# A change to a kernel

A Trainium2 kernel in Tile. Each change is traced through the code before it is run; then its result is given, and at the end why.

## The inputs

From the reference program:

~~~python
D_MODEL = 1024
BATCH = 1
SEQ = 2048
DEPTH = 1
N_HEADS = 16
HEAD_DIM = D_MODEL // N_HEADS
N_MIXERS = 2
CHUNK = 64
LEFT_CHUNKS = 8
BAND = (LEFT_CHUNKS + 1) * CHUNK
REL_CLIP = 128
N_REL = (CHUNK - 1) + REL_CLIP + 1
Q_BLOCK = 128
D_FF = int(math.ceil(D_MODEL * 8 / 3 / 256) * 256)
N_A_LAYERS = (DEPTH + N_MIXERS - 1) // N_MIXERS
RMS_EPS = 1e-6
kernel_name = "hybrid_chunkattn_stickbreak_trunk"
_drawn_inputs = setup_inputs
def setup_inputs(seed: int = 0) -> dict:
    key = jax.random.key(seed)
    ks = jax.random.split(key, 12)
    d, f = D_MODEL, D_FF
    nrm = lambda k, shape, fan: jax.random.normal(k, shape, jnp.float32) * (fan ** -0.5)
    gain = lambda k: 1.0 + 0.02 * jax.random.normal(k, (DEPTH, d), jnp.float32)
    return {
        "x": jax.random.normal(ks[0], (BATCH, SEQ, d), jnp.float32),
        "g_pre_mix": gain(ks[1]),
        "g_post_mix": gain(ks[2]),
        "w_qkv": nrm(ks[3], (DEPTH, d, 3 * d), d),
        "w_o": nrm(ks[4], (DEPTH, d, d), d),
        "rel_bias": 0.5 * jax.random.normal(ks[5], (N_A_LAYERS, N_HEADS, N_REL), jnp.float32),
        "g_pre_ffn": gain(ks[6]),
        "g_post_ffn": gain(ks[7]),
        "w_gate": nrm(ks[8], (DEPTH, d, f), d),
        "w_up": nrm(ks[9], (DEPTH, d, f), d),
        "w_down": nrm(ks[10], (DEPTH, f, d), f),
    }
def setup_inputs(seed=0):
    import zlib
    import numpy as np
    out = dict(_drawn_inputs(seed))
    spreads = {}
    factors = {'g_post_mix': 3.414, 'g_pre_ffn': 3.305, 'g_post_ffn': 4.957}
    for name, (base, spread) in spreads.items():
        noise = np.random.default_rng([zlib.crc32(name.encode()), seed]).standard_normal(out[name].shape)
        drawn = base * np.exp(spread * noise) if base else spread * noise
        out[name] = __import__('jax').numpy.asarray(drawn.astype(out[name].dtype))
    for name, factor in factors.items():
        out[name] = (out[name] * factor).astype(out[name].dtype)
    return out
~~~

## The kernel

This version passes the check below. Parts that the changes do not touch are left out, as marked.

~~~python
from collections import deque
from contextlib import ExitStack
import concourse.bass as bass
import concourse.tile as tile
from concourse import mybir
from concourse._compat import with_exitstack
from concourse.masks import make_identity
F32 = mybir.dt.float32
F32R = mybir.dt.float32r
AF = mybir.ActivationFunctionType
ALU = mybir.AluOpType
PSUM = bass.MemoryType.PSUM
DRAM = bass.MemoryType.DRAM
P = 128
D = 1024
SEQ = 2048
# ... lines 17 to 19 left out
KT = D // P
HALF = 512
GROUP = 2 * HALF
NG = SEQ // GROUP
NF = DFF // P
# ... lines 25 to 29 left out
BLOCKS = ("B11", "B21", "T1", "T2", "B22", "T3", "T4")
FACTOR = {"B11": "A11", "B21": "A12", "T1": "S1", "T2": "S2", "B22": "S4", "T3": "S3", "T4": "A22"}
BLOCK_AT = {"A11": 0, "A21": 1, "A22": 2, "A12": 3}
C512 = 0.216
# ... lines 34 to 48 left out
):
    nc = tc.nc
    pe, act, dve, pool, sp = nc.tensor, nc.scalar, nc.vector, nc.gpsimd, nc.sync
    const = ctx.enter_context(tc.tile_pool(name="const", bufs=1))
    dram = ctx.enter_context(tc.tile_pool(name="dram", bufs=1, space=DRAM))
    wp = ctx.enter_context(tc.tile_pool(name="wp", bufs=2))
    hp = ctx.enter_context(tc.tile_pool(name="hp", bufs=2))
    xp = ctx.enter_context(tc.tile_pool(name="xp", bufs=2))
    ps = ctx.enter_context(tc.tile_pool(name="ps", bufs=2, space=PSUM))
# ... lines 58 to 64 left out
    sp.dma_start(gt, gains)
    PRE_MIX, POST_MIX, PRE_FFN, POST_FFN = range(4)
    x1_d = [dram.tile([P, KT, HALF], F32, name=f"x1_{i}") for i in range(2 * NG)]
    attn_d = [[dram.tile([P, HALF], F32, name=f"attn_{p}_{i}") for p in range(NPAIR)] for i in range(2 * NG)]
    khist_d = [[dram.tile([P, 2, HALF], F32, name=f"kh_{p}_{g}") for p in range(NPAIR)] for g in range(NG - 1)]
    vhist_d = [[dram.tile([P, 4, 256], F32, name=f"vh_{j}_{g}") for j in range(NPAIR // 2)] for g in range(NG - 1)]
    y_d = [dram.tile([P, KT, HALF], F32, name=f"y_{i}") for i in range(2)]
    a_d = [{n: dram.tile([P, NF // 2, HALF], F32, name=f"a{n}_{g}") for n in BLOCKS} for g in range(NG)]
# ... lines 73 to 76 left out
    with tc.tile_pool(name="extp", bufs=1) as extp:
        ext = extp.tile([NH, EXT], F32, name="ext")
        dve.memset(ext, 0.0)
        sp.dma_start(ext[:, 64 : 64 + N_REL], rel_bias)
# ... lines 81 to 83 left out
        )
        sp.dma_start(ext_d, ext)
    plan, roomy = [], set()
    for g in range(NG):
        plan += [w_a[n] for n in range(3 * NPAIR // 2)]
        plan += [w_o[c] for c in range(4)] * 2
        if g == 0:
            roomy |= set(range(len(plan) - 6, len(plan) + 2))
    ready = []
    def w_tile(name):
        return tuple(wp.tile([P, 1024], F32R, tag=t, name=f"{t}_{name}", bufs=4) for t in ("whi", "wlo"))
    def split_part(hi, lo, raw):
        act.activation(hi, raw, AF.Copy)
        dve.tensor_tensor(lo, raw, hi.bitcast(F32), op=ALU.subtract)
    def fetch():
        n = len(ready)
        if n == len(plan):
            return
        tiles = [w_tile(f"{n}_{c}") for c in range(2)]
        raw = None
        if n in roomy:
            raw = phase["ap"].tile([P, 4 * HALF], F32, tag="q", name=f"raw_{n}", bufs=2)
            sp.dma_start(raw, plan[n])
# ... lines 107 to 121 stand in the diff
            self.tiles = tiles
        def part(self, which, k, c):
            n = (k % 4) * 256
            return self.tiles[k // 4][which][:, n + c.start : n + c.stop]
        def hi(self, k, c=slice(0, 256)):
            return self.part(0, k, c)
        def lo(self, k, c=slice(0, 256)):
            return self.part(1, k, c)
    def take(ahead=True):
        n = taken[0]
        taken[0] += 1
        if len(ready) == n:
            fetch()
        if ahead:
            fetch()
        return Slab(ready[n])
    def dense_bank(n, wide=False):
        if "psf" in phase and n % 2:
            return phase["psf"].tile([P, HALF], F32, tag="pd", name="mm", bufs=6)
        if wide and n % 2:
            return phase["psa"].tile([P, 4, P], F32, tag="tt", name="mm", bufs=2).rearrange("p a b -> p (a b)")
        return ps.tile([P, HALF], F32, tag="mm", name="mm")
    def products(pt, a_hi, a_lo, b_hi, b_lo, first, last, go_on=False):
        pe.matmul(pt, a_hi, b_hi, start=first, stop=False, skip_group_check=go_on)
        pe.matmul(pt, a_hi, b_lo, start=False, stop=False, skip_group_check=go_on)
        pe.matmul(pt, a_lo, b_hi, start=False, stop=last, skip_group_check=go_on)
    later = deque()
    credit = [0.0]
    def tick(w):
        credit[0] += w
        while later and credit[0] >= later[0][0]:
            cost, step = later.popleft()
            credit[0] -= cost
            step()
        if not later:
            credit[0] = 0.0
    def drain():
        while later:
            later.popleft()[1]()
    def pause(w):
        return [(w, lambda: None)]
    turn = [0]
    def scratch(name):
        n = turn[0] % 9
        if "fp" in phase:
            turn[0] += 1
        if "fp" in phase and n >= 4:
            return phase["fp"].tile([P, HALF], F32, tag="tmp", name=name, bufs=5)
        return xp.tile([P, 640], F32, tag="sc", name=name, bufs=4)
    def narrow(name):
        return scratch(name)[:, :HALF]
# ... lines 173 to 176 left out
    def add_square(src, total, first, eng=dve, sq=None):
        if first:
            act.activation(total, src, AF.Square)
            return
        if sq is None:
            sq = scratch("sq")[:, : src.shape[-1]]
        act.activation(sq, src, AF.Square)
        eng.tensor_tensor(total, total, sq, op=ALU.add)
    def rstd_steps(total, dst, wait=8.0, keep=None, bank=None):
        nb = total.shape[-1] // P
        bank = bank or norm_bank
        r = {}
        def by_token():
            pt = bank("pssq")
            for b in range(nb):
                pe.matmul(pt[:, 0, b : b + 1], total[:, b * P : b * P + P], ones[:, 0:1], start=True, stop=True)
            m = const.tile([P, 4], F32, tag="ms", name="ms", bufs=2)
            dve.tensor_scalar(m[:, :nb], pt[:, 0, :nb], 1.0 / D, EPS, op0=ALU.mult, op1=ALU.add)
            r[0] = const.tile([P, 4], F32, tag="rs", name="rs", bufs=2) if keep is None else keep
            pool.tensor_tensor(r[0][:, :nb], m[:, :nb], neg_half.to_broadcast([P, nb]), op=ALU.pow)
        return [(1.0, by_token)] + pause(wait) + [(1.0, lambda: spread(r[0], dst, bank))]
    def norm_bank(name):
        return ps.tile([P, 4, P], F32, tag="mm", name=name)
    def spread(r, dst, bank=norm_bank):
# ... lines 201 to 205 left out
    class Prep:
# ... lines 207 to 213 left out
        def load(self, w=1.6):
            def one(k):
                def go():
                    if k == 0:
                        self.buffer()
                    sp.dma_start(self.t[:, k, :], self.src[:, k, :])
                    add_square(self.t[:, k, :], self.total, k == 0)
                return w, go
            return [one(k) for k in range(KT)]
        def rstd(self, wait=8.0, bank=None):
            return [(0.0, lambda: later.extendleft(reversed(rstd_steps(self.total, self.r, wait, bank=bank))))]
# ... lines 225 to 243 left out
        def split(self, w=1.0, odd=None):
            def one(k):
                def go():
                    if k == 0:
                        self.ht = Cols(self.s)
                        hts[self.s] = self.ht
                    h = self.t[:, k, :]
                    split(self.ht.hi(k), self.ht.lo(k), h, odd if odd and k % 2 else dve)
                    self.done.add(k)
                return w, go
            return [one(k) for k in range(KT)]
    def split(hi, lo, src, eng=dve):
        act.activation(hi, src, AF.Copy)
        eng.tensor_tensor(lo, src, hi.bitcast(F32), op=ALU.subtract)
    def hb_tile(n, dtype=F32R, shape=(2, 4, HALF)):
        n_ht[0] += 1
        pool_ = hp if n < 4 else phase["fp"]
        return pool_.tile([P, *shape], dtype, tag=f"hb{n}", name=f"hb{n}_{n_ht[0]}", bufs=1)
    class Cols:
        def __init__(self, s):
            self.tiles = [hb_tile(2 * s), hb_tile(2 * s + 1)]
        def hi(self, k, c=slice(0, HALF)):
            return self.tiles[k // 4][:, 0, k % 4, c]
        def lo(self, k, c=slice(0, HALF)):
            return self.tiles[k // 4][:, 1, k % 4, c]
    class Post:
        def __init__(self, y, total, gain, res, dst):
            self.y, self.total, self.gain, self.res, self.dst = y, total, gain, res, dst
        def square(self, dt, src, sq=None):
# ... lines 273 to 275 left out
        def rstd(self, wait=8.0):
            return rstd_steps(self.total, self.total, wait)
        def finish(self, w, share):
            def one(dt):
                def go():
                    y, io = self.y[dt], self.res[:, dt, :]
                    dve.scalar_tensor_tensor(
                        y, y, gt[:, self.gain, dt : dt + 1], self.total, op0=ALU.mult, op1=ALU.mult
                    )
                    (dve if dt % 4 < share else pool).tensor_tensor(io, io, y, op=ALU.add)
                    if dt % 2:
                        sp.dma_start(self.dst[:, dt - 1 : dt + 1, :], self.res[:, dt - 1 : dt + 1, :])
                return w, go
            return [one(dt) for dt in range(KT)]
# ... lines 290 to 304 left out
    phase = {}
# ... lines 306 to 311 left out
        sp.dma_start(t, bass.AP(tensor=e.tensor, offset=e.offset, ap=[[1, P], [1, 640]]))
# ... lines 313 to 348 left out
    def keep_qk(g, s, p, which, t):
# ... lines 350 to 360 left out
        here = slice((s + 1) * HALF, (s + 2) * HALF)
# ... lines 362 to 372 left out
    class Attend:
# ... lines 374 to 378 left out
        def blocks(self, ib):
# ... lines 380 to 382 left out
        def scores(self, ib):
# ... lines 384 to 388 left out
            cols = slice(ib * P, ib * P + P)
# ... lines 390 to 396 left out
            for h in range(2):
                c0 = cuts[h][0]
# ... lines 399 to 402 left out
            for h in range(2):
                c0 = cuts[h][0]
# ... lines 405 to 421 left out
        def transposed(self, ib, fill):
# ... lines 423 to 425 left out
            cols = slice(ib * P, ib * P + P)
            sc = [self.sc.pop((ib, h)) for h in range(2)]
            blocks = self.blocks(ib)
            for h in range(2):
                part = blocks[:4]
# ... lines 431 to 433 left out
                dst = self.pT[:, h, 0 : len(part), cols]
# ... lines 435 to 445 left out
        def output(self):
# ... lines 447 to 450 left out
            terms = [(0, cur, 0, 0, HALF)]
# ... lines 452 to 479 left out
    def o_half(g, s, beside, at):
        while (g, s) not in ats:
            yield None
        src = ats[g, s]
# ... lines 484 to 486 left out
        tag, per, bufs = (("k", 6, 2), ("v", 2, 5))[s]
# ... lines 488 to 491 left out
        def total():
# ... lines 493 to 496 left out
        if not last:
            sums, sq = total()
            post = Post(y, sums, POST_MIX, x[i], x1_d[i])
            posts[g, s] = post
        def part(pt, dt, ks):
            c = slice((dt % 2) * P, (dt % 2) * P + P)
            for k in ks:
                products(
                    pt, w.hi(k, c), w.lo(k, c), src.hi(k), src.lo(k), k == 0, k == KT - 1
                )
                yield 3 * C512
        for d2 in range(KT // 2):
# ... lines 509 to 511 left out
            pts = {}
            for dt in (2 * d2, 2 * d2 + 1):
                if dt == at:
                    while ("pv", g, 1, NPAIR - 1) not in said:
                        yield None
                    if last and s == 0:
                        drain()
# ... lines 519 to 521 left out
                if d2 == 0 and s == 0:
                    if dt == 0:
                        for n in range(2):
                            pts[n] = ps.tile([P, HALF], F32, tag="mm", name="py")
# ... lines 526 to 546 left out
    class Blocks:
# ... lines 548 to 552 left out
        def sums(self, w):
            steps = []
            for t in range(2):
                def one(k, t=t):
                    if k == 0:
                        self.total = nrm_tile("total")
                    c = io("sum")
                    sp.dma_start(c, self.src[t][:, k, :])
                    add_square(c, self.total, k == 0)
                steps += [(w, lambda k=k, one=one: one(k)) for k in range(KT)]
                steps.append((3.0, lambda t=t: rstd_steps(self.total, None, keep=self.r[t])[0][1]()))
            return steps
# ... lines 565 to 567 left out
                row = phase["fp"].tile([P, HALF], F32, tag="tot", name="row", bufs=2)
# ... lines 569 to 576 left out
        def put(self, name, k, src):
# ... lines 578 to 580 left out
        def first(self, w):
            steps, c = [], {}
            def load(k):
                if k == 0:
                    t = xp.tile([P, 10 * HALF], F32, tag="big", name="sums", bufs=1)
                    self.wait = t.rearrange("p (k c) -> p k c", k=10)
                c[k] = [io("b11"), io("b12"), io("b22")]
                for dst, t, kk in zip(c[k], (0, 1, 1), (k, k, k + 4)):
                    self.column(dst, t, kk)
                self.column(self.wait[:, 4 + k, :], 0, k + 4)
            def sums(k):
                b11, b12, b22 = c[k]
                t3, t4 = self.wait[:, k, :], self.wait[:, 4 + k, :]
                dve.tensor_tensor(t3, b22, b12, op=ALU.subtract)
                dve.tensor_tensor(b12, b12, b11, op=ALU.subtract)
                dve.tensor_tensor(b22, b22, b12, op=ALU.subtract)
                dve.tensor_tensor(t4, t4, b22, op=ALU.subtract)
            def put(k):
                for name, src in zip(("B11", "T1", "T2"), c.pop(k)):
                    self.put(name, k, src)
            for k in range(4):
                steps += [(w, lambda k=k, f=f: f(k)) for f in (load, sums, put)]
            return steps
        def all(self, w):
            steps, c = [], {}
            def load(k):
                c[k] = [io("b11"), io("b12"), io("b22"), narrow("b21")]
                for dst, t, kk in zip(c[k], (0, 1, 1, 0), (k, k, k + 4, k + 4)):
                    self.column(dst, t, kk)
            def one(k):
                b11, b12, b22, b21 = c[k]
                for name, src in (("B11", b11), ("B22", b22), ("B21", b21)):
                    self.put(name, k, src)
            def two(k):
                b11, b12, b22, b21 = c[k]
                t3 = narrow("t3")
                dve.tensor_tensor(t3, b22, b12, op=ALU.subtract)
                dve.tensor_tensor(b12, b12, b11, op=ALU.subtract)
                self.put("T3", k, t3)
                self.put("T1", k, b12)
            def three(k):
# ... lines 622 to 624 left out
                self.put("T2", k, b22)
                self.put("T4", k, b21)
            for k in range(4):
                steps += [(w, lambda k=k, f=f: f(k)) for f in (load, one, two, three)]
            return steps
        def second(self, w):
            def one(k, name, t):
                c = io("b2")
                self.column(c, t, k + 4)
                self.put(name, k, c)
            return [(w, lambda k=k, n=n, t=t: one(k, n, t)) for n, t in (("B21", 0), ("B22", 1)) for k in range(4)]
        def third(self, w):
            return [
                (w, lambda k=k, n=n, at=at: self.put(n, k, self.wait[:, at + k, :]))
                for n, at in (("T3", 0), ("T4", 4))
                for k in range(4)
            ]
    NC = NF // 2
    def weight_sums(src, dst):
        t = {}
        def load(n):
            t[n] = phase["ap"].tile(list(src[n].shape), F32, tag="ws", name=f"ws_{n}", bufs=4)
            sp.dma_start(t[n], src[n])
        def add(out_, a, b, op):
            dve.tensor_tensor(t[out_], t[a], t[b], op=op)
        sums = (
# ... lines 651 to 658 stand in the diff
    def gate_up_sums(c):
        return weight_sums({n: w_gu[c, BLOCK_AT[n]] for n in BLOCK_AT}, {n: sum_gu[n][:, c, :] for n in sum_gu})
    def down_sums(c):
        def at(t):
            return t[:, c, :] if c == 0 else t[:, c : c + 2, :].rearrange("p a b -> p (a b)")
        return weight_sums({n: at(w_d[BLOCK_AT[n]]) for n in BLOCK_AT}, {n: at(sum_d[n]) for n in sum_d})
    stream, loaded, made, used = [], [], [], [0]
    def ffn_ahead(u):
        while len(loaded) < len(stream) and len(loaded) <= u + stream[len(loaded)][2]:
            loaded.append(stream[len(loaded)][0]())
        while len(made) < len(loaded) and len(made) <= u + stream[len(made)][3]:
            made.append(stream[len(made)][1](loaded[len(made)]))
    def ffn_take():
        ffn_ahead(used[0])
        used[0] += 1
        return made[used[0] - 1]
    def gate_up_stream(c, n):
        a = FACTOR[n]
        def load():
            raw = phase["fp"].tile([P, 1024], F32, tag="w4", name="raw4", bufs=4)
            sp.dma_start(raw, w_gu[c, BLOCK_AT[a]] if a in BLOCK_AT else sum_gu[a][:, c, :])
            return raw
        def make(raw):
            w = w_tile(f"gu{c}_{n}")
# ... lines 683 to 716 stand in the diff
        big = xp.tile([P, 10, HALF], F32, tag="big", name="terms", bufs=1)
        def product(pts, name, first, after):
            hi, lo = ffn_take()
            for i in range(2):
                for k in range(4):
                    c = slice(i * HALF + k * P, i * HALF + k * P + P)
                    products(
                        pts[i], hi[:, c], lo[:, c], b.t[name][:, 0, k, :], b.t[name][:, 1, k, :],
                        first and k == 0, k == 3, not first,
                    )
                    yield 3 * C512
                after(i)
        def finish(gate, up):
            dve.tensor_tensor(gate, gate, up, op=ALU.mult)
        for c in range(NC):
            p1, p5, u2 = ([big[:, 3 * n + c % 2, :], big[:, 3 * n + 2, :]] for n in range(3))
            t = {}
            def copy(pts, dst):
                return lambda i: act.activation(dst[i], pts[i], AF.Copy)
            def put(n):
                sp.dma_start(a_d[g][n][:, c, :], t[n])
            def c11(i):
                if i == 0:
                    t["B11"] = narrow("b11")
                    act.activation(t["B11"], pa[0], AF.Silu)
                else:
                    finish(t["B11"], pa[1])
                    put("B11")
            def u(i):
                dve.tensor_tensor(u2[i], pb[i], p1[i], op=ALU.add)
                dve.tensor_tensor(p5[i], p5[i], p1[i], op=ALU.add)
            def closing(pts, terms, then):
                def go(i):
                    dve.tensor_tensor(terms[i], pts[i], terms[i], op=ALU.add)
                    if i == 0:
                        act.activation(terms[0], terms[0], AF.Silu)
                    else:
                        finish(*terms)
                        then(terms[0])
                return go
            def sub(n, a, b_, to=None):
                t[n] = narrow(n) if to is None else to
                dve.tensor_tensor(t[n], a, b_, op=ALU.subtract)
            def c12(x_):
                t["B12"] = x_
                sub("T1", x_, t["B11"])
                put("T1")
            def c22(x_):
                t["B22"] = x_
                put("B22")
                sub("T3", x_, t["B12"], t["B12"])
                put("T3")
                sub("T2", x_, t["T1"])
                put("T2")
            def c21(x_):
                t["B21"] = x_
                put("B21")
                sub("T4", x_, t["T2"])
                put("T4")
            pa = [bank("pa") for _ in range(2)]
            yield from product(pa, "B11", True, copy(pa, p1))
            yield from product(pa, "B21", False, c11)
            pc = [bank("pc") for _ in range(2)]
            yield from product(pc, "T1", True, copy(pc, p5))
            pb = [bank("pb") for _ in range(2)]
            yield from product(pb, "T2", True, u)
            yield from product(pc, "B22", False, closing(pc, u2, c12))
# ... lines 784 to 854 stand in the diff
        def sums(self, w):
            def one(dt):
                if dt == 0:
                    self.total = nrm_tile("total")
                c = io("y")
                sp.dma_start(c, self.y[:, dt, :])
                add_square(c, self.total, dt == 0)
            return [(w, lambda dt=dt: one(dt)) for dt in range(KT)]
        def rstd(self, wait):
            return [(0.0, lambda: later.extendleft(reversed(rstd_steps(self.total, self.total, wait))))]
        def write(self, w):
            def one(dt):
                y, res = io("y"), io("res")
                sp.dma_start(y, self.y[:, dt, :])
                sp.dma_start(res, self.res[:, dt, :])
                dve.scalar_tensor_tensor(
                    y, y, gt[:, self.gain, dt : dt + 1], self.total, op0=ALU.mult, op1=ALU.mult
                )
                dve.tensor_tensor(y, res, y, op=ALU.add)
                sp.dma_start(self.dst[:, dt, :], y)
            return [(w, lambda dt=dt: one(dt)) for dt in range(KT)]
    def begin(weights):
        ap = phase["ap"]
        a, b = heads
        u = Cols(0)
        stage = hb_tile(2, F32, (KT, HALF))
        raw = hb_tile(3, F32, (KT * HALF,))
        for n in range(2):
            ready.append([w_tile(f"{n}_{c}") for c in range(2)])
# ... lines 884 to 886 left out
        for k in range(KT):
            if k % 2 == 0:
                s = slice(k * 256, k * 256 + 512)
                sp.dma_start(raw[:, s], plan[0][:, s])
                to = ready[0][k // 4]
                part = slice(k % 4 * 256, k % 4 * 256 + 512)
                split_part(to[0][:, part], to[1][:, part], raw[:, s])
            h = stage[:, k, :]
            sp.dma_start(h, x[0][:, k, :])
            act.activation(u.hi(k), h, AF.Copy, scale=g_[:, k : k + 1])
            dve.scalar_tensor_tensor(
                u.lo(k), h, g_[:, k : k + 1], u.hi(k).bitcast(F32), op0=ALU.mult, op1=ALU.subtract
            )
        total = xp.tile([P, HALF], F32, tag="io", name="total_0", bufs=3)
        for k in range(KT):
            add_square(stage[:, k, :], total, k == 0, pool)
        for c in range(2):
            s = slice(c * 1024, c * 1024 + 1024)
            part = raw[:, 2048 + c * 1024 : 3072 + c * 1024]
            sp.dma_start(part, plan[1][:, s])
            split_part(*ready[1][c], part)
        for k in range(KT):
            sp.dma_start(second.t[:, k, :], x[1][:, k, :])
# ... lines 910 to 913 left out
        pts = []
        for which in range(2):
            pt = ps.tile([P, HALF], F32, tag="mm", name="pqk")
            c = slice(which * P, which * P + P)
            for k in range(KT):
                products(pt, qw.hi(k, c), qw.lo(k, c), u.hi(k), u.lo(k), k == 0, k == KT - 1)
                yield 3 * C512
            pts.append(pt)
        def bank(name):
            return phase["psa"].tile([P, 4, P], F32, tag="po", name=name, bufs=1)
        def square(k):
            return 0.4, lambda: add_square(second.t[:, k, :], second.total, k == 0)
        later.extend(pause(1.5) + rstd_steps(total, rstd, 4.0, keep=r, bank=bank))
        later.extend([square(k) for k in range(KT)] + second.rstd(4.0, bank))
        both = zip(second.norm(), second.split(odd=pool))
        later.extend((0.2, step) for pair in both for _, step in pair)
        v = ap.tile([P, 4, 256], F32, tag="v", name="v_0", bufs=5)
        for t2 in range(2):
            pt = phase["psa"].tile([P, 2, 256], F32, tag="tt", name="pv_", bufs=2)
            for n in range(2):
                c = slice((2 * t2 + n) * P, (2 * t2 + n) * P + P)
                for k in range(KT):
                    products(pt[:, n, :], u.hi(k, c), u.lo(k, c), vw.hi(k), vw.lo(k), k == 0, k == KT - 1)
                    yield 3 * C256
            for n in range(2):
                m = 2 * t2 + n
                act.activation(v[:, m, :], pt[:, n, :], AF.Copy, scale=r[:, m : m + 1])
        vs[0, 0, 0] = v
        ts = []
        for which in range(2):
            t = xp.tile([P, HALF], F32, tag="io", name="t", bufs=3)
            dve.scalar_tensor_tensor(t, pts[which], (0.125, 1.0)[which], rstd, op0=ALU.mult, op1=ALU.mult)
            ts.append(t)
        drain()
        for which in range(2):
            keep_qk(0, 0, 0, which, ts[which])
        weights.extend((qw, vw))
        again = Prep(0, x[0], PRE_MIX)
        again.r = rstd
        later.extend(again.load_only() + again.norm() + again.split())
    def dense():
        halves = [slice(0, HALF), slice(HALF, GROUP)]
        for g in range(NG):
            for p in range(NPAIR):
                if p > 0:
                    qw = take()
                else:
                    if g == 0:
                        weights = []
                        yield from begin(weights)
                        qw, vw = weights
                    else:
                        qw, vw = take(ahead=False), take(ahead=False)
                        last = posts[g - 1, 1]
                        sp1 = preps[1].split()
                        near = last.rstd()
                        later.extend(sp1[:4] + near[:1] + sp1[4:] + near[2:] + last.write(0.7))
                        yield from qk_job(g, 0, 0, qw)
                        drain()
                        yield from v_job(g, 0, 0, vw)
                    said.add(("qk", g, 0, 0))
                    if g > 0:
                        said.add(("start", g))
                    yield from qk_job(g, 1, 0, qw)
                    said.add(("qk", g, 1, 0))
                    fetch()
                    yield from v_job(g, 1, 0, vw)
                    if g == 0:
# ... lines 982 to 994 stand in the diff
                if p % 2 == 0:
                    vw = take()
                    for s in range(2):
                        yield from v_job(g, s, p // 2, vw)
            n = 2 * (g + 1)
            if g == NG - 1:
                yield from o_half(g, 0, blocks[0].spreads() + pause(1.0) + blocks[0].first(2.5), 4)
                drain()
                yield from o_half(g, 1, blocks[0].second(3.0), 0)
                drain()
                break
            preps = [Prep(s, x[n + s], PRE_MIX) for s in range(2)]
            yield from o_half(
                g, 0, preps[0].load(w=1.5) + pause(3.0) + preps[0].rstd() + pause(1.0) + preps[0].norm(), 4
            )
            drain()
            load, write = preps[1].load(w=2.0), posts[g, 0].write(2.0)
            yield from o_half(
                g, 1,
                preps[0].split(1.2) + load[:3] + posts[g, 0].rstd() + load[3:] + write[:5] + preps[1].rstd()
                + write[5:] + preps[1].norm(),
                0,
            )
            drain()
        for step in blocks[0].third(0.0):
            step[1]()
        for g in range(NG):
            i = 2 * g
            if g == 0:
                later.extend(pause(56.0))
                for t in range(2):
                    late = Late(y_d[t], POST_MIX, x[2 + t], x1_d[2 + t])
                    later.extend(late.sums(6.0) + late.rstd(6.0) + late.write(10.0))
                later.extend(blocks[1].sums(8.0) + blocks[1].spreads())
            else:
                for late in halves:
                    later.extend(late.sums(6.0) + late.rstd(6.0) + late.write(10.0))
            yield from gate_up(g, blocks[g])
            drain()
# ... lines 1034 to 1040 stand in the diff
                yield from down(g, spill)
                drain()
                continue
# ... lines 1044 to 1072 stand in the diff
        phase["fp"] = stack_f.enter_context(tc.tile_pool(name="fp", bufs=2))
        phase["psf"] = stack_f.enter_context(tc.tile_pool(name="psf", bufs=2, space=PSUM))
    said = set()
    posts = {}
# ... lines 1077 to 1087 stand in the diff
    def fill(t):
        owed[0] += t
        while owed[0] > 0:
            c = next(work)
            if c is None:
                owed[0] = 0.0
                return
            spent[0] += c
            owed[0] -= c
            tick(c / (3 * C512))
    def until(key):
        while key not in said:
            c = next(work)
            assert c is not None, key
            spent[0] += c
            owed[0] -= c
            tick(c / (3 * C512))
    for g in range(NG):
        until(("start", g))
        spent[0] = owed[0] = 0.0
        jobs = [Attend(g, i % 2, i // 2) for i in range(2 * NPAIR)]
        due, total = [], 0.0
        for p in range(NPAIR):
# ... lines 1111 to 1114 left out
            for kind, s in seq:
                total += QK_COST if kind == "qk" else V_COST
                i = 2 * p + s
                due.append((4 * i - 1.4 if kind == "qk" else 4 * i + 4, total))
# ... lines 1119 to 1141 left out
    for c in work:
        tick(c / (3 * C512))
    drain()
    stack_f.close()
_INS = ["x", "gains", "w_a", "w_o", "rel_bias", "w_gu", "w_d"]
def _layout(inputs):
    import numpy as np
    a = {k: np.asarray(v) for k, v in inputs.items()}
    def rows(w):
        return np.transpose(w.reshape(-1, P, w.shape[1]), (1, 0, 2))
# ... lines 1152 to 1173 left out
def kernel(**inputs):
# ... lines 1175 to 1180 left out
    for name in _INS:
        v = np.ascontiguousarray(laid[name])
        arrays[f"in_{name}"] = v
        args.append(nc.dram_tensor(f"in_{name}", v.shape, mybir.dt.from_np(v.dtype), kind="ExternalInput").ap())
# ... lines 1185 to 1190 left out
~~~

## The check

Each version is built for the chip and then run in the instruction-level simulator with its race detector on. The run must end, and the outputs must be finite and agree with the reference within bounds. A version can fail by a data race, a semaphore race, a deadlock, NaN or inf, wrong values, a read of memory that it has not written, or a refusal by the build. The simulator fills memory that was never written with NaN and refuses most reads of bytes that still belong to an earlier tile. Tile gives a tile its slot at its first write; tiles of one tag take their slots in the order in which the code first writes them, while other ready work may be reordered; a deadlock over slots is found when the kernel is built.

## Change 1, to the kernel above

~~~diff
--- before.py
+++ after.py
@@ -107,15 +107,21 @@
         for c in range(2):
             here = slice(c * 1024, c * 1024 + 1024)
             if n in roomy:
-                part = raw[:, here]
+                part, ins = raw[:, here], None
             else:
                 if "fp" in phase:
                     part = phase["fp"].tile([P, 1024], F32, tag="w4", name=f"raw_{n}_{c}", bufs=4)
                 else:
                     part = wp.tile([P, 1024], F32, tag="raw", name=f"raw_{n}_{c}", bufs=1)
-                sp.dma_start(part, plan[n][:, here])
+                ins = sp.dma_start(part, plan[n][:, here])
             split_part(*tiles[c], part)
         ready.append(tiles)
+        if units and n in UNIT_AT:
+            with tc.issue_after(ins.ins):
+                for _, step in units.popleft():
+                    step()
+    UNIT_AT = set(range(2, 12)) | set(range(22, 32))
+    units = deque()
     taken = [0]
     class Slab:
         def __init__(self, tiles):
@@ -651,8 +657,8 @@
             ("A22", "A21", "A22", ALU.add), ("A21", "A11", "A21", ALU.subtract),
             ("A11", "A22", "A11", ALU.subtract), ("A12", "A12", "A11", ALU.subtract),
         )
-        steps = [(0.5, lambda n=n: load(n)) for n in ("A11", "A21", "A22", "A12")] + pause(6.0)
-        steps += [(2.0, lambda a=a: add(*a)) for a in sums] + pause(4.0)
+        steps = [(0.5, lambda n=n: load(n)) for n in ("A11", "A21", "A22", "A12")]
+        steps += [(2.0, lambda a=a: add(*a)) for a in sums]
         for n, at in (("S1", "A22"), ("S3", "A21"), ("S2", "A11"), ("S4", "A12")):
             steps.append((0.5, lambda n=n, at=at: sp.dma_start(dst[n], t[at])))
         return steps
@@ -683,34 +689,22 @@
             split_part(*w, raw)
             return w
         return load, make, 4, 3
-    odd = [0]
-    def down_stream(g, n, cs, c0, cols):
+    def down_stream(g, n, c):
         a = FACTOR[n]
-        m = len(cs) * HALF
         def load():
-            odd[0] += 1
-            if odd[0] % 2:
-                raw = phase["fp"].tile([P, 1024], F32, tag="rawx", name="raw_x", bufs=1)
-            else:
-                raw = wp.tile([P, 1024], F32, tag="raw", name="raw_d", bufs=1)
+            raw, cols = narrow("raw_d"), narrow("raw_a")
             src = w_d[BLOCK_AT[a]] if a in BLOCK_AT else sum_d[a]
-            sp.dma_start(raw[:, :m], src[:, cs[0] : cs[0] + len(cs), :].rearrange("p a b -> p (a b)"))
-            cols_ = []
-            for c in cs:
-                cols_.append(narrow("raw_a")[:, :cols])
-                sp.dma_start(cols_[-1], a_d[g][n][:, c, c0 : c0 + cols])
-            return raw, cols_
+            sp.dma_start(raw, src[:, c, :])
+            sp.dma_start(cols, a_d[g][n][:, c, :])
+            return raw, cols
         def make(got):
-            raw, cols_ = got
-            w = w_tile(f"d{g}_{n}_{cs[0]}_{c0}")
-            split_part(w[0][:, :m], w[1][:, :m], raw[:, :m])
-            acts = []
-            for r in cols_:
-                t = phase["fp"].tile([P, 2, HALF], F32R, tag="w4", name="a", bufs=4)
-                split(t[:, 0, :cols], t[:, 1, :cols], r)
-                acts.append(t)
-            return w, acts
-        return load, make, 2, 1
+            raw, cols = got
+            hi, lo = (t[:, :HALF] for t in w_tile(f"d{g}_{n}_{c}"))
+            split_part(hi, lo, raw)
+            t = phase["fp"].tile([P, 2, HALF], F32R, tag="w4", name="a", bufs=4)
+            split(t[:, 0, :], t[:, 1, :], cols)
+            return hi, lo, t
+        return load, make, 4, 3
     def bank(name):
         return phase["psf"].tile([P, HALF], F32, tag="pd", name=name, bufs=6)
     def gate_up(g, b):
@@ -784,71 +778,86 @@
             yield from product(pb, "T3", False, closing(pb, p5, c22))
             yield from product(pb, "T4", False, closing(pb, p1, c21))
     def down_order(g):
-        chunks = [[0]] + [[c, c + 1] for c in range(1, NC, 2)]
-        for n in ("B11", "T1", "B21", "B22", "T2", "T3", "T4"):
-            parts = ((0, HALF),) if n != "T4" or g < NG - 1 else ((0, HALF // 2), (HALF // 2, HALF // 2))
-            for c0, cols in parts:
-                for cs in chunks:
-                    yield n, cs, c0, cols
+        return ("B11", "T1", "B21", "B22", "T2", "T3", "T4") if g < NG - 1 else (
+            "B11", "T1", "T2", "T3", "B22", "B21", "T4")
     def down(g, store, between=lambda n: None):
+        end = g == NG - 1
         p = xp.tile([P, 10, HALF], F32, tag="big", name="terms", bufs=1)
         p1, p5 = ([p[:, 4 * n + d, :] for d in range(4)] for n in range(2))
-        def four(late):
+        whole = slice(0, HALF)
+        def four(late=False):
             return [
                 bank("pd") if d < 2 or not late else ps.tile([P, HALF], F32, tag="mm", name="pd")
                 for d in range(4)
             ]
-        def product(pts, first, after):
-            for m in range(len(range(0, NC, 2))):
-                (hi, lo), acts = ffn_take()
+        def product(pts, first, after, parts=(whole,), tail=2):
+            def part(item, m, d, here):
+                hi, lo, a = item
+                w = slice(d * P, d * P + P)
+                products(
+                    pts[d][:, here], hi[:, w], lo[:, w], a[:, 0, here], a[:, 1, here],
+                    first and m == 0, m >= NC - tail - 1, not first or m >= NC - tail,
+                )
+                return 3 * C512 * (here.stop - here.start) / HALF
+            for m in range(NC - tail):
+                item = ffn_take()
                 for d in range(4):
-                    for n, a in enumerate(acts):
-                        cols = pts[d].shape[-1]
-                        w = slice(n * HALF + d * P, n * HALF + d * P + P)
-                        products(
-                            pts[d], hi[:, w], lo[:, w], a[:, 0, :cols], a[:, 1, :cols],
-                            first and m == 0, m == NC // 2 and n == len(acts) - 1, not first,
-                        )
-                        yield 3 * C512 * cols / HALF
-                    if m == NC // 2:
-                        after(d)
+                    yield part(item, m, d, whole)
+            items = []
+            for here in parts:
+                for d in range(4):
+                    for m in range(tail):
+                        if len(items) == m:
+                            items.append(ffn_take())
+                        yield part(items[m], NC - tail + m, d, here)
+                    after(d, here)
+                between_parts(here)
+        def between_parts(here):
+            if here.start or here.stop < HALF:
+                between(1 if here.start == 0 else 2)
         def copy(pts, to):
-            return lambda d: act.activation(to[d], pts[d], AF.Copy)
+            return lambda d, _: act.activation(to[d], pts[d], AF.Copy)
         def add(a, b_):
             return lambda dst: dve.tensor_tensor(dst, a, b_, op=ALU.add)
-        pa = four(False)
+        pa, pb = four(), four(True)
         yield from product(pa, True, copy(pa, p1))
-        pb = four(True)
         yield from product(pb, True, copy(pb, p5))
-        yield from product(
-            pa, False, lambda d: store(0, d, 0, HALF, lambda dst: act.activation(dst, pa[d], AF.Copy))
-        )
-        yield from product(pb, False, lambda d: None)
-        pc = four(False)
         u2 = {}
-        def u(d):
-            u2[d] = narrow("u2")
+        if end:
+            terms = hb_tile(1, F32, (KT, HALF))
+            u2 = {d: terms[:, d, :] for d in range(4)}
+            u3 = {d: terms[:, 4 + d, :] for d in range(4)}
+        else:
+            u3 = p1
+            yield from product(
+                pa, False, lambda d, _: store(0, d, whole, lambda dst: act.activation(dst, pa[d], AF.Copy))
+            )
+            yield from product(pb, False, lambda d, _: None)
+        pc = four()
+        def u(d, _):
+            if not end:
+                u2[d] = narrow("u2")
             dve.tensor_tensor(u2[d], pc[d], p1[d], op=ALU.add)
         yield from product(pc, True, u)
-        for d in range(4):
-            store(1, d, 0, HALF, add(pb[d], u2[d]))
-        def c22(d):
-            dve.tensor_tensor(p1[d], pc[d], p1[d], op=ALU.add)
-            store(1, 4 + d, 0, HALF, add(p1[d], p5[d]))
+        def c12(d, _):
+            store(1, d, whole, add(pb[d], u2[d]))
+        if not end:
+            for d in range(4):
+                c12(d, 0)
+        def c22(d, _):
+            dve.tensor_tensor(u3[d], pc[d], p1[d], op=ALU.add)
+            store(1, 4 + d, whole, add(u3[d], p5[d]))
         yield from product(pc, False, c22)
-        between(0)
-        if g < NG - 1:
-            pe_ = four(True)
-            yield from product(pe_, True, lambda d: store(0, 4 + d, 0, HALF, add(pe_[d], p1[d])))
-            return
-        for part in range(2):
-            c0, cols = part * HALF // 2, HALF // 2
-            pe_ = [b[:, :cols] for b in four(part == 0)]
-            yield from product(
-                pe_, True,
-                lambda d: store(0, 4 + d, c0, cols, add(pe_[d], p1[d][:, c0 : c0 + cols])),
-            )
-            between(1 + part)
+        if end:
+            yield from product(pb, False, c12)
+            between(0)
+            p2 = four()
+            yield from product(p2, True, lambda d, _: store(0, d, whole, add(p2[d], p1[d])))
+        p4 = four(not end)
+        yield from product(
+            p4, True, lambda d, here: store(0, 4 + d, here, add(p4[d][:, here], u3[d][:, here])),
+            (slice(0, HALF // 2), slice(HALF // 2, HALF)) if end else (whole,), 4 if end else 2,
+        )
     class Late:
         def __init__(self, y, gain, res, dst):
             self.y, self.gain, self.res, self.dst = y, gain, res, dst
@@ -982,13 +991,8 @@
                         drain()
                         said.add(("start", g))
                     continue
-                if g == 0 and p == 1:
-                    for c in range(NC):
-                        later.extend(gate_up_sums(c))
                 if g == NG - 1 and p == 2:
-                    later.extend(blocks[0].sums(5.0))
-                    for c in [0] + list(range(1, NC, 2)):
-                        later.extend(down_sums(c))
+                    later.extend(blocks[0].sums(8.0))
                 for s in range(2):
                     yield from qk_job(g, s, p, qw)
                     said.add(("qk", g, s, p))
@@ -1034,7 +1038,7 @@
             if g == 0:
                 halves = [Late(y_d[t], POST_FFN, x1_d[i + t], out[i + t]) for t in range(2)]
                 later.extend(blocks[1].all(12.0))
-                def spill(t, dt, c0, cols, put):
+                def spill(t, dt, here, put):
                     dst = narrow("y")
                     put(dst)
                     sp.dma_start(y_d[t][:, dt, :], dst)
@@ -1044,29 +1048,23 @@
             N = HALF // 2
             y = [hb_tile(4 + t, F32, (KT, HALF)) for t in range(2)]
             res = [hb_tile((6, 0)[t], F32, (KT, HALF)) for t in range(2)]
-            total = []
+            total, begun = [], set()
             for t in range(2):
                 sp.dma_start(res[t], x1_d[i + t])
                 total.append(phase["fp"].tile([P, HALF], F32, tag="tot", name="total", bufs=2))
-            def keep(t, dt, c0, cols, put):
-                here = slice(c0, c0 + cols)
+            def keep(t, dt, here, put):
                 put(y[t][:, dt, here])
-                add_square(y[t][:, dt, here], total[t][:, here], dt == 0)
+                add_square(y[t][:, dt, here], total[t][:, here], t not in begun)
+                begun.add(t)
             def post_of(t, here):
                 return Post([y[t][:, dt, here] for dt in range(KT)], total[t][:, here], POST_FFN,
                             res[t][:, :, here], out[i + t][:, :, here])
             def ended(n):
-                if n == 0:
-                    post = post_of(1, slice(0, HALF))
-                    free = lambda name: bank(name).rearrange("p (b t) -> p b t", b=4)
-                    later.extend(
-                        pause(6.0) + rstd_steps(post.total, post.total, 6.0, bank=free) + post.finish(2.0, 4)
-                    )
-                    return
-                drain()
-                post = post_of(0, slice(n * N - N, n * N))
-                later.extend(pause(2.0 if n == 1 else 0.0) + rstd_steps(post.total, post.total, 4.0))
-                later.extend(post.finish(3.0, 4) if n == 1 else post.finish(0.0, 2))
+                post = post_of(*((1, slice(0, HALF)), (0, slice(0, N)), (0, slice(N, HALF)))[n])
+                wait, w, share = ((4.0, 2.0, 2), (1.0, 0.5, 3), (0.0, 0.0, 2))[n]
+                if n:
+                    drain()
+                later.extend(pause(wait) + rstd_steps(post.total, post.total, 5.0) + post.finish(w, share))
             yield from down(g, keep, ended)
             drain()
     def open_ffn():
@@ -1077,11 +1075,13 @@
     blocks = [Blocks(g) for g in range(NG)]
     for g in range(NG):
         stream.extend(gate_up_stream(c, n) for c in range(NC) for n in BLOCKS)
-        stream.extend(down_stream(g, n, cs, c0, cols) for n, cs, c0, cols in down_order(g))
+        stream.extend(down_stream(g, n, c) for n in down_order(g) for c in range(NC))
     stack_a, stack_f = ExitStack(), ExitStack()
     ctx.enter_context(tc.manual_schedule(engines={mybir.EngineType.PE}))
     phase["ap"] = stack_a.enter_context(tc.tile_pool(name="ap", bufs=2))
     phase["psa"] = stack_a.enter_context(tc.tile_pool(name="psa", bufs=2, space=PSUM))
+    units.extend(gate_up_sums(c) for c in range(NC))
+    units.extend(down_sums(c) for c in [0] + list(range(1, NC, 2)))
     work = dense()
     spent = [0.0]
     owed = [0.0]
~~~

### Trace

1. The hunks, in order.
- `fetch`: keeps `ins` and, for `n in UNIT_AT`, traces one weight-sum unit inside `tc.issue_after(ins.ins)` (tag `ws`, DRAM `sum_gu`/`sum_d`).
- `weight_sums`: the two pauses go.
- `down_stream`: one chunk per item; raw and cols become two scratch tiles; the lookahead goes from 2, 1 to 4, 3; tag `rawx` and `raw_d` in `wp` go.
- `down_order`/`down`: a new block order for the last group, a `tail` of held items, early `stop`, column parts, and `terms` in tag `hb1`.
- `dense`: weight sums leave `later`; the `sums` weight goes from 5 to 8.
- `spill` of group 0; final group: `keep` with `begun`, `ended`.
- Setup: the stream has one item per chunk; `units` is filled.

2. Is `ins` ever None where a unit runs? D_FF is 2816, so NF=22, NC=11, NG=2. With 8 pairs `plan` has 12+8 entries per group, and `roomy` is range(14, 22). `UNIT_AT` is 2..11 and 22..31, which is disjoint from it, so `ins` is the DMA of c=1. Items 0 and 1 are appended by `begin`.

3. Do all units run before their sums are read? There are 11 + 6 = 17 units: ten at n=2..11, seven at n=22..28. In group 1, p=0 takes 20 and 21 and `fetch()` reaches 22; p=1 reaches 23, p=2 25, p=3 26, p=4 28. This is still inside the projections, where `phase["ap"]` is needed. `gate_up_stream` loads from `sum_gu` at the earliest from `ffn_ahead(-2)` in `o_half`, which is traced later. The down units cover chunks 0, 1-2, ..., 9-10, thus all 11.

4. Can a unit lock itself up? It writes four `ws` tiles, adds in place, then stores. The next unit's loads wait for those adds and stores. The NoSync edges point to a DMA traced before. Removing the pauses moves only issue positions; Tile still orders load, add and store by the tiles.

5. Do item shapes and names fit? `src[:, c, :]` is [128, 512], like `raw`; `hi, lo` are the first 512 columns of the [128, 1024] tiles; `w` of d=3 is 384..512. `make` returns three values and only `down` unpacks three. The stream is built from `down_order(g)`, while `down` writes out its product order separately.

6. Does the order match the products? Group 0: pa B11, pb T1, pa B21, pb B22, pc T2, pc T3, p4 T4, as returned. Last group: pa B11, pb T1, pc T2, pc T3, pb B22, p2 B21, p4 T4, as returned. The algebra: the first output is P(B21)+p1 with p1 unchanged, because `u3` is a separate half of `terms`; the others are pb+u2, u3+p5 and p4+u3. Group 0 has `u3 = p1`, overwritten only after `u2` was formed and `pa` stored. The values agree with the old form.

7. PSUM flags. With tail 2, m=0 starts, m=8 has `last` true, and m=9, 10 come with start False and `skip_group_check`. The Trainium skill's PSUM page says a matmul without `first_mm` adds where the bit is set and that `last_mm` has no observable effect, so the sum goes on. With tail 4, m=0..6 cover the whole bank and 7..10 go over columns 0..255, then 256..511, all with bits set. DVE reads the left half of a bank that PE later writes on the right; these are the same tile, and Tile serialises same-bank pairs of two engines within a tile.

8. Banks. `pd` has 6: pa takes 4, pb 2, plus two `mm`. pc takes pa's slots, in the last group after the copies to p1, in group 0 after the stores of the B21 product. In the last group p2 needs 4: pc's are freed by `c22`, pb's by `c12`. p4 takes two idle ones and two of p2's after `store(0, d, ...)`. Those stores go straight from PSUM to `y` by DVE, needing no later matmul.

9. Weight slots: `whi`, `wlo` and `w4` have 4 each, and items u..u+3 are made. Taking m=10 in a tail of 2 traces make(u+4), which needs the slot of m=9, still to be read for d=1..3. Does PE wait on u+4? No: those matmuls use items made long ago, and other engines' ready work may pass. With tail 4 in T4, items 7..10 are held, exactly four, and they end the stream, so nothing is asked beyond them.

10. The seam from down(0) to gate_up(1) in `w4`: taking D7 traces raw G0, then `a` of D10; G0 takes D6's slot, D10 takes D7's. D8, D9 and D10 need only these. No cycle.

11. Scratch: 4 `sc` + 5 `tmp`. Could loads, `u2`, `y` and `blocks[1].all` block each other? A bad case would be `b21` held in one tag with four `u2` while `t3` comes behind them. `all(12.0)` has 16 steps, done by tick 192. Each item gives 4 ticks, a product 44, so T2 is ticks 177..220 and its tail, where `u` runs, is about 213..220. `b21` is gone by then. What stays is loads u+4 and u+5, freed once PE has read the tail items, and `y`, freed by its DMA. The in-order writes therefore go on. Whether left-out `put` or `column` take scratch cannot be seen.

12. The seam gate_up to down: D0..D3 are loaded while the last chunk runs. The early loads read `a_d[g]["B11"]` chunks 0..3, whose `put` is traced earlier. `closing` frees PSUM into `big`, not into scratch. Later products T1, T2 and so on are loaded after `gate_up` ended.

13. `terms = hb_tile(1, F32, (KT, HALF))` is 16 KiB, the size of shape (2, 4, HALF). In `down(1)`, `y` uses hb4, hb5 and `res` hb6, hb0; hb1 is otherwise free once gate_up(1)'s readers are done, and Tile waits for them. Columns 0..3 are written by `u`, 4..7 by `c22`, before their reads. Removing `rawx` gives space back.

14. `keep` and the totals: t=1 is first written by `c22` d=0 over the whole width, t=0 by the p2 store d=0, also whole. The parts then only add to initialised columns. `begun` therefore replaces `dt == 0` correctly, since dt=4 now comes first for t=1.

15. `ended(0)` comes after all eight t=1 rows. `ended(1)` comes after columns 0..255 of dt 4..7, `ended(2)` after the rest; `between_parts` gives 1 for start 0 and stop 256, 2 for start 256, and nothing for whole. The row-sum matmul goes to a `mm` bank, freed by `c12`. PE waits there on squares whose scratch sits behind load(u+5) only; that make needs the slot of u+1, already consumed. No cycle.

16. `blocks[0].sums(8.0)` starts at p==2; `x1_d` of group 0 was written before the `drain()` at p=0. It precedes `spreads` in the same queue, and `drain()` at dt 4 finishes it.

17. Weighing. No certain fault was found. The riskiest new access is the items held over a tail with only four slots; it is closed by tail 4 occurring only where the stream ends, and by the tail-2 matmuls needing no later item. What remains is scratch use in unseen lines and the form of `ins.ins` at the builder. The forecast is a pass, with deadlock as the first alternative.

Verdict before the run: it passes the check (chance of passing: 80 in 100).

### Result

The version passed the check.

## Why change 1 passed

A near version read memory that it had not written, or went out of bounds:

~~~text
RuntimeError: Attempt to read data for sbuf tensor total_19960 (id: 2686) accessed memory that's potentially conflicting with
  - row_14245 (line 574, id: 1828)
~~~

From that version to this one:

~~~diff
--- before.py
+++ after.py
@@ -1049,5 +1049,5 @@
             y = [hb_tile(4 + t, F32, (KT, HALF)) for t in range(2)]
             res = [hb_tile((6, 0)[t], F32, (KT, HALF)) for t in range(2)]
-            total = []
+            total, begun = [], set()
             for t in range(2):
                 sp.dma_start(res[t], x1_d[i + t])
@@ -1055,5 +1055,6 @@
             def keep(t, dt, here, put):
                 put(y[t][:, dt, here])
-                add_square(y[t][:, dt, here], total[t][:, here], dt == 0)
+                add_square(y[t][:, dt, here], total[t][:, here], t not in begun)
+                begun.add(t)
             def post_of(t, here):
                 return Post([y[t][:, dt, here] for dt in range(KT)], total[t][:, here], POST_FFN,
~~~

In the last group `down_order` now ends with `"B22", "B21", "T4"`. For `t=1`, `c22` runs first, inside the T3 product, and calls `store(1, 4 + d, whole, ...)`, so the first row to reach `keep` is dt=4. The rows dt=0..3 come later, from `c12` after B22. `total[1]` is a fresh tile of tag `tot`, and `add_square` writes it without reading only when `first` is true.

The line that keeps this right is `add_square(y[t][:, dt, here], total[t][:, here], t not in begun)`, followed by `begun.add(t)`. The first row stored starts the sum, whatever its dt. For `t=0` the first row is dt=0 from `p2`, whole width, so the later half-width parts add onto columns already written.

The near version differs only in `dt == 0`. At dt=4 it went straight to `eng.tensor_tensor(total, total, sq, op=ALU.add)`. The message names a read of `total_19960` against `row_14245`; the printed `row` tile has the same tag `tot` with `bufs=2`. At dt=0 it would next have overwritten the sum and lost dt 4..7 (not run).

In the kernel before the change `dt == 0` was sound: `store(1, d, ...)` for d=0..3 stood before `c22`. The deciding rule, that an accumulator's first access must write it, follows from the code and the message.

On a chip. No chip run of this version is shown, and a pass in the simulator leaves that open.

The trace in hindsight. Step 14 decided it: it names `c22` d=0 as the first writer of `total` for t=1 and says "dt=4 now comes first for t=1", which is what the near version tripped on. Recounted: NC=11, 17 units at n=2..11 and 22..28, `roomy` 14..21, T2 at ticks 177..220, held items 7..10. The pass settles the doubts of step 11 on scratch and step 17 on `ins.ins`, for this build and simulator only. Step 13 on readers of hb1, step 16 on the sources of `sums` and on where `spreads` is queued, and step 11 on `put` and `column` rested partly on left-out lines.

To carry over. When a change reorders the products that feed an accumulator, list the first store to each accumulator in the new order and check that the "first" flag follows that order rather than a fixed row index.
